# A change to a kernel

A Trainium2 kernel in Tile. Each change is traced through the code before it is run; then its result is given, and at the end why.

## The inputs

From the reference program:

~~~python
D_MODEL = 1024
BATCH = 1
SEQ = 1024
DEPTH = 1
GRID_W = 64
D_MIX = D_MODEL
D_CONV = D_MIX // 2
D_ATTN = D_MIX - D_CONV
HEAD_DIM = 64
N_HEADS = D_ATTN // HEAD_DIM
CONV_WIDTH = 31
NA_ROWS = 8
NA_COLS = 16
D_FF = -(-8 * D_MODEL // (3 * 256)) * 256
D_IN = 2 * D_CONV + 3 * D_ATTN
EPS = 1e-6
kernel_name = "hybrid_conformer_conv_neighbourhood_attn_block"
_drawn_inputs = setup_inputs
def setup_inputs(seed: int = 0) -> dict:
    key = jax.random.key(seed)
    ks = jax.random.split(key, 16)
    f32 = jnp.float32
    n = lambda k, shape, s: (jax.random.normal(k, shape, f32) * s).astype(f32)
    return {
        "x": n(ks[0], (BATCH, SEQ, D_MODEL), 1.0),
        "norm1_g": 1.0 + n(ks[1], (DEPTH, D_MODEL), 0.02),
        "w_in": n(ks[2], (DEPTH, D_MODEL, D_IN), D_MODEL ** -0.5),
        "q_norm_g": 1.0 + n(ks[3], (DEPTH, HEAD_DIM), 0.02),
        "k_norm_g": 1.0 + n(ks[4], (DEPTH, HEAD_DIM), 0.02),
        "rpb": n(ks[5], (DEPTH, N_HEADS, 2 * NA_ROWS - 1, 2 * NA_COLS - 1), 0.1),
        "dw_kernel": n(ks[6], (DEPTH, CONV_WIDTH, D_CONV), CONV_WIDTH ** -0.5),
        "dw_bias": n(ks[7], (DEPTH, D_CONV), 0.02),
        "conv_ln_g": 1.0 + n(ks[8], (DEPTH, D_CONV), 0.02),
        "conv_ln_b": n(ks[9], (DEPTH, D_CONV), 0.02),
        "w_out": n(ks[10], (DEPTH, D_MIX, D_MODEL), D_MIX ** -0.5),
        "norm2_g": 1.0 + n(ks[11], (DEPTH, D_MODEL), 0.02),
        "w_gate": n(ks[12], (DEPTH, D_MODEL, D_FF), D_MODEL ** -0.5),
        "w_up": n(ks[13], (DEPTH, D_MODEL, D_FF), D_MODEL ** -0.5),
        "w_down": n(ks[14], (DEPTH, D_FF, D_MODEL), D_FF ** -0.5),
    }
def setup_inputs(seed=0):
    import zlib
    import numpy as np
    out = dict(_drawn_inputs(seed))
    spreads = {}
    factors = {'norm1_g': 5.151,
     'q_norm_g': 8.0,
     'k_norm_g': 8.0,
     'rpb': 5.783,
     'dw_bias': 11.391,
     'conv_ln_g': 19.796,
     'conv_ln_b': 19.197,
     'norm2_g': 4.093}
    for name, (base, spread) in spreads.items():
        noise = np.random.default_rng([zlib.crc32(name.encode()), seed]).standard_normal(out[name].shape)
        drawn = base * np.exp(spread * noise) if base else spread * noise
        out[name] = __import__('jax').numpy.asarray(drawn.astype(out[name].dtype))
    for name, factor in factors.items():
        out[name] = (out[name] * factor).astype(out[name].dtype)
    return out
~~~

## The kernel

This version passes the check below. Parts that the changes do not touch are left out, as marked.

~~~python
import numpy as np
import concourse.bass as bass
import concourse.tile as tile
from concourse import bacc, bass_utils, mybir
F32 = mybir.dt.float32
F32R = mybir.dt.float32r
AF = mybir.ActivationFunctionType
OP = mybir.AluOpType
PSUM = bass.MemoryType.PSUM
P = 128
D = 1024
S = 1024
# ... lines 13 to 64 left out
def build(ctx, tc, a):
# ... lines 66 to 118 left out
    def want(src, name, dst, sub=(pool,)):
        chunks.append((src, name, dst, sub))
    def issue(queue=None):
        if pos[0] < len(chunks):
            src, name, _, _ = chunks[pos[0]]
# ... lines 124 to 131 left out
    def take(n=1, ahead=True):
        for _ in range(n):
# ... lines 134 to 136 left out
            _, _, dst, sub = chunks[i]
# ... lines 138 to 140 left out
            if ahead and pos[0] < i + 4:
# ... lines 142 to 158 left out
    def g_pair(name, into):
        def dst():
            hl = (G(name + "h", F32R), G(name + "l", F32R))
            into.append(hl)
            return hl
        return dst
    def quad(name, into):
        held, n = [], [0]
        def dst():
            if not held:
                held.append(H(name, F32R))
# ... lines 170 to 172 left out
            into.append(hl)
# ... lines 174 to 187 left out
    def wo_dst(d, k0):
        def dst():
            if (d, k0 // 4) == (1, 1):
                if not woq:
                    woq.append(H(f"wo{d}{k0}", F32R))
# ... lines 193 to 207 left out
    FIRST, SECOND, ALL = slice(0, 256), slice(256, 512), slice(0, 512)
# ... lines 209 to 211 left out
    def load_xt(h, kp, sl):
        if (h, kp) not in xr:
            xr[h, kp] = G(f"xt{h}{kp}").rearrange("p (k s) -> p k s", s=512)
        ks = slice(1, 2) if (h, kp, sl) == (0, 0, FIRST) else slice(0, 2)
        nc.sync.dma_start(xr[h, kp][:, ks, sl], a["xt"][h, kp][:, ks, sl])
# ... lines 217 to 241 left out
    for _ in range(9):
# ... lines 243 to 286 left out
    def r_rows(h):
        if not rb:
            rb.append(G("rb"))
# ... lines 290 to 306 left out
    def channel_sum(c):
        if c == 1:
            cs.append(G("cs"))
# ... lines 310 to 316 left out
    def conv_taps():
        for c in range(4):
# ... lines 319 to 329 left out
            for _ in range(2 * len(SIDE)):
# ... lines 331 to 336 left out
    def side_taps():
        for c in range(4):
# ... lines 339 to 342 left out
            aside.append([pa, False])
# ... lines 344 to 358 left out
    def pump(n):
        for _ in range(n):
# ... lines 361 to 397 left out
    TD, TQ = {"m6": 0, "m7": 1, "m5": 2, "m4": 3}, {"P5": 0, "P6": 1, "P7": 2, "P3": 3}
# ... lines 399 to 411 left out
        to, w = [rows_of_(sums_of[n][q], e) for q in (0, what)]
        return to[o:min(o + m, to.shape[0])], w[o:min(o + m, to.shape[0])]
    def first(count=1):
        for n, o in [firsts.pop(0) for _ in range(min(count, len(firsts)))]:
            nc.sync.dma_start(*piece(n, o, 1, 512, 128 if n < 4 else 160))
    def add(count=1):
        for n, o in [adds.pop(0) for _ in range(min(count, len(adds)))]:
# ... lines 419 to 424 left out
    def step(post=None, n_taps=4):
        todo = pend[:]
        pend.clear()
        if post is not None:
            pend.append(post)
# ... lines 430 to 435 left out
    def head_post(n, t, z, lag=7):
        def f(n_taps):
# ... lines 438 to 442 left out
            woven.append(lambda: head_T(n, t, zn))
        return f
    def glu_step(c, h, part, accs, extra=None):
# ... lines 446 to 460 left out
        def val(n_taps):
            if h == 0:
                u.append([G(f"u{c}"), False])
# ... lines 464 to 469 left out
    def bias_tables():
# ... lines 471 to 495 left out
        for ty in (0, 2, 1):
            aside_dma.extend(lambda ty=ty, j=j: run(ty, j) for j in range(16))
            for rh in range(2):
                aside_dma.append(lambda rh=rh, ty=ty: fill2(rh, ty))
# ... lines 500 to 502 left out
    def behind(n=6):
        for _ in range(n):
# ... lines 505 to 575 left out
    glu_step(0, 1, 1, accs, lambda _: r_rows(1))
# ... lines 577 to 648 left out
    def score_mm(i):
# ... lines 650 to 655 left out
        for hh in range(2):
# ... lines 657 to 659 left out
            out.append(s)
# ... lines 661 to 776 left out
    late_ps.append(ctx.enter_context(tc.tile_pool(name="psd", bufs=1, space=PSUM)))
# ... lines 778 to 798 left out
    def proj(m, h, ks, sel=None, every=1):
        out = cols(acc[m, h], sel)
        for n, k in enumerate(ks):
# ... lines 802 to 812 left out
    def conv_dev(h):
        sq = []
        for c in range(4):
            w = of(c, h)
            dve.scalar_tensor_tensor(w, cw["m", h], -1.0 / 512, w, OP.mult, OP.add)
            sq.append(ST(f"sd{h}{c}"))
# ... lines 819 to 857 left out
    def fill(m, *ks):
# ... lines 859 to 862 left out
        proj(m, 0, ks, OUTER)
# ... lines 864 to 996 left out
    ON_POOL = {("S3", 0), ("S3", 3), ("A22", 1), ("S4", 3), ("S1", 2), ("S1", 3), (3, 2), (3, 4),
               (4, 2), (4, 4), (5, 1), (0, "m4"), (0, "m5"), (1, "m6")}
    ON_DVE = {(3, "m3"), (3, "m7"), (2, "m5"), (4, "m3"), (4, "m5"), (4, "m7"), (5, "m5"), (5, "m6")}
    QUAD_DVE = {("m1", 6, "P1"), ("m2", 6, "P1"), ("m2", 8, "P1"), ("m1", 4, "P6"), ("m1", 8, "P6"), ("m2", 8, "P7")}
    TOK_POOL, TOK_DVE = {("m2", 1), ("m2", 3)}, {("m1", 2), ("m2", 2), ("m2", 4)}
# ... lines 1002 to 1012 left out
    ORDER = ("m1", "m6", "m7", "m2", "m5", "m4", "m3")
    ms = [m + h * QF for m in range(QF) for h in range(2)]
    products = [(i, p) for i0 in (0, 2) for p in ("m1", "m2") for i in (i0, i0 + 1)]
    products += [(i, p) for p in ("m7", "m4", "m6", "m5", "m3") for i in range(2)]
    PARTS = {"m1": {-7: ("P1", "P6"), -5: ("P2", "P5", "P7"), -3: ("P3", "P4")},
             "m2": {-1: ("P1", "P6"), 0: ("P2", "P5", "P7"), 2: ("P3", "P4")}}
    FIRST_I = {"m1": 4, "m2": 6}
    parted = lambda i, p: i >= FIRST_I.get(p, FB)
    products += [(i, p) for i in range(2, FB) for p in ORDER if not parted(i, p) and (i > 3 or p not in ("m1", "m2"))]
    starts = {i: products.index((i, "m6")) for i in range(2, FB, 2)}
    parts_at = {}
    for i, n0 in starts.items():
        for m, at_ in PARTS.items():
            for o, g in at_.items() if parted(i, m) else ():
                parts_at.setdefault(n0 + o, []).append((m, i, g))
    LEAD = {"load": 2, "P1": -2, "P6": -2, "P7": -2, "P4": -1}
    EARLY = [(i, p) for i0, ps_ in ((0, ("m1", "m2", "m7", "m4", "m6", "m5")), (2, ("m1", "m2")), (0, ("m3",))) for p in ps_
             for i in (i0, i0 + 1)]
    tasks = [(EARLY.index(ip) if ip in EARLY else n, ip) for n, ip in enumerate(products)]
    for n, gs in parts_at.items():
        for m, i, g in gs:
            tasks += [(n - LEAD[q] - 0.5, (m, i, q)) for q in (("load",) if "P1" in g else ()) + g if q in LEAD]
    tasks.sort(key=lambda w: w[0])
    quad, raw4, sum4 = {}, {}, {}
    def prep_part(m, i, p):
        j, o, sub = (m, i), 512 * (m == "m2"), dve if (m, i, p) in QUAD_DVE else pool
# ... lines 1039 to 1045 left out
        if p == "P1":
            quad[j, 0] = lr(G(f"qa{i}{m}", F32R))
            split(*quad[j, 0], w[:, :512], (sub,))
        elif p == "P6":
# ... lines 1050 to 1056 left out
        elif p == "P7":
# ... lines 1058 to 1065 left out
    def quarter_of(m, q):
        k, c = divmod(q, 2)
        k = 2 * k + HK * (m == "m2")
        return [w[:, k:k + 2, c * 256:c * 256 + 256] for w in h2]
    def tok_sum(m, n):
# ... lines 1071 to 1073 left out
        for k in range(2):
            x11, x12, x21, x22 = [xT[2 * q + k + HK * (m == "m2")][:, e:e + 256] for q in range(2) for e in (0, 256)]
# ... lines 1076 to 1086 left out
    TOK = {17: [(tok_split, "m1", 2)], 18: [(tok_split, "m1", 1)], 19: [(tok_split, "m1", 3)], 21: [(tok_split, "m1", 4)],
           31: [(tok_split, "m2", 3)], 33: [(tok_split, "m2", 1)], 34: [(tok_split, "m2", 2)], 37: [(tok_split, "m2", 4)]}
    def part(m, i, p):
        j = (m, i)
        if p == "P1":
            tmp4[j] = ST(f"qu{i}{m}"), {}
        t, banks = tmp4[j]
        w = {"P1": 0, "P2": 0, "P6": 1, "P5": 1, "P3": 1}.get(p, 2)
        if p in ("P1", "P6", "P7"):
            banks[w] = (tp if w == 2 else mm)(f"q{i}{w}{m}")
        acc = banks[w][:, :256]
        q, h = {"P1": (0, 0), "P2": (0, 1), "P5": (1, 0), "P6": (1, 1), "P7": (2, 0), "P3": (2, 1), "P4": (3, 0)}[p]
        l = [w[:, h * 256:h * 256 + 256] for w in quad[j, q]]
        n = {"P5": 1, "P6": 2, "P7": 3, "P4": 4}.get(p)
        r = tok4[m, n] if n else quarter_of(m, {"P1": 0, "P2": 2, "P3": 3}[p])
        for k in range(2):
            mac(acc, [w[:, k * P:(k + 1) * P] for w in l], [w[:, k] for w in r],
                k == 0 and p in ("P1", "P6", "P7"), k == 1)
        c1, u = t[:, :256], t[:, 256:]
        if p == "P2":
            if m == "m1":
# ... lines 1108 to 1110 left out
        to = gt if m == "m1" else sl
        o = {"P2": lambda: to[i][:, :256], "P3": lambda: to[i][:, 256:512], "P4": lambda: to[i + 1][:, :256],
             "P5": lambda: to[i + 1][:, 256:512], "P7": lambda: to[i + 1][:, 256:512], "P1": lambda: c1,
             "P6": lambda: u}[p]()
        r = gt[i + 1][:, 768:] if m == "m2" else o
        if p in ("P1", "P2"):
            act.copy(o, acc)
        else:
            dve.tensor_tensor(r if p == "P5" else o, acc, {"P4": u, "P7": r}.get(p, c1), OP.add)
        if m == "m2" and p in ("P3", "P4"):
            b = i + (p == "P4")
            dve.tensor_tensor(sl[b], sl[b], gt[b][:, :512], OP.add)
            act.activation(sl[b], sl[b], AF.Silu)
    def prep(n=1, upto=None):
        while tasks and (n > 0 if upto is None else tasks[0][0] <= upto):
# ... lines 1126 to 1131 left out
            if i > 3 and p == "m6":
                add()
            if i > 1 and p in ("m6", "m7"):
                t_sums(i, (1, 2) if p == "m6" else (3, 4))
            b = {"m1": (0, 0), "m2": (0, 1), "m3": (1, 1)}.get(p)
            m = {"m5": 0, "m6": 1, "m7": 2, "m4": 3}.get(p)
            src = lr(raw_gu[i, b[0]])[b[1]] if b else lr(tsum[i, m // 2])[m % 2]
            if i < 4 and p in ("m1", "m2"):
                top[i, p] = lr(tq_slot(("tqb", "tqc")[i // 2], i % 2 + 2 * (p == "m2"), F32R))
# ... lines 1141 to 1144 left out
            if p == ("m7" if i in (2, 3) or parted(i, "m2") else "m2"):
                load_gu(i + 2, 0)
            if p == "m3":
# ... lines 1148 to 1186 left out
    for kb, at_ in enumerate(((2, 0), (2, 3), (2, 6), (3, 1), (3, 4), (3, 7), (4, 3), (4, 7))):
        beside.setdefault(at_, []).append(lambda kb=kb: h2_one(kb))
    for m, h in units:
        part_ = CONV if (m, h) in acc else ATTN + CONV
        for n in range(KB):
            woven.append(lambda fs=beside.get((m if h else m - KB, n), ()): [f() for f in fs])
# ... lines 1193 to 1204 left out
            first(2)
        if h == 1 and m in (1, 2, 3, 4, 5, 6):
            prep(2)
    sop["A11"], sop["A12"] = ([[w[:, o + k] for k in range(HK)] for w in h2] for o in (0, HK))
    sd = dr.tile([QF, P, 7 * 512], F32, name="sd")
    LEFT = {"m1": "A11", "m2": "A12", "m3": "S4", "m4": "A22", "m5": "S1", "m6": "S2", "m7": "S3"}
    gt, bank, sl, u2, late = {}, {}, {}, {}, []
    def product(i, p):
        w = {"m1": "A", "m2": "A", "m7": "D", "m4": "D"}.get(p, "B")
        alone = p == "m2" and parted(i, "m1")
        first = p in ("m1", "m6", "m7") or alone
        if alone:
            if i % 2 == 0:
                pair_sl[0] = cx(f"A{i}"), cx(f"A{i + 1}")
            bank[i, w] = pair_sl[0][i % 2]
        elif first:
            bank[i, w] = (tp if w == "D" and i > 1 else mm)(f"{w}{i}")
        acc, (th, tl), s = bank[i, w], top.pop((i, p)), sop[LEFT[p]]
        for k in range(HK):
            mac(acc, [q[:, k * P:(k + 1) * P] for q in (th, tl)], [s[h][k] for h in range(2)],
                k == 0 and first, k == HK - 1)
            weave()
        return acc
    def gate2(i, acc):
        dve.tensor_tensor(acc, acc, u2[i], OP.add)
        act.activation(acc, acc, AF.Silu)
    def up2(i, r, acc):
        dve.tensor_tensor(r, acc, r, OP.mult)
        keep(i, 1, r)
    def evac(i, p, acc):
        if p == "m1":
            gt[i] = G(f"g{i}")
        l, r = lr(gt[i])
        if p == "m1":
            act.copy(l, acc)
        elif p == "m6":
            u2[i] = ST(f"u2{i}")
            dve.tensor_tensor(u2[i], acc, l, OP.add)
            if i < 2:
                gate2(i, bank[i, "D"])
        elif p == "m2":
            sl[i] = ST(f"sl{i}") if i < 4 else acc
            if parted(i, "m1"):
                dve.tensor_tensor(acc, acc, l, OP.add)
            act.activation(sl[i], acc, AF.Silu)
        elif p in ("m5", "m7"):
            dve.tensor_tensor(r, acc, l if p == "m7" else r, OP.add)
            if i < 2 and p == "m5":
                up2(i, r, bank[i, "D"])
        elif p == "m3":
            dve.tensor_tensor(l, acc, l, OP.add)
            late.append(lambda: (dve.tensor_tensor(l, sl[i], l, OP.mult), keep(i, 0, l)))
        elif i > 1:
            gate2(i, acc)
            late.append(lambda: up2(i, r, acc))
    kept = {}
    def keep(i, j, w):
        k, h = divmod(i, 2)
        kept[h, j] = w
        if (j, h) != (1, 0):
            c = {(0, 0): 4, (0, 1): 5, (1, 1): 6}[j, h]
            nc.sync.dma_start(sd[k][:, c * 512:(c + 1) * 512], w)
        seen.add((i, j))
        if all((2 * k + hh, jj) in seen for hh in range(2) for jj in range(2)):
            g11, g21, g12, g22 = kept[0, 0], kept[0, 1], kept[1, 0], kept[1, 1]
            q = [G(f"sd{k}{n}") for n in range(2)]
            (s1, s2), (s3, s4) = lr(q[0]), lr(q[1])
            def f(n):
                o, x, y = ((s1, g22, g21), (s2, s1, g11), (s3, g11, g21), (s4, g12, s2))[n]
                if n % 2:
                    dve.scalar_tensor_tensor(o, x, -1.0, y, OP.mult, OP.subtract)
                else:
                    dve.tensor_tensor(o, x, y, OP.subtract)
                if n in (1, 3):
                    nc.sync.dma_start(sd[k][:, n // 2 * 1024:n // 2 * 1024 + 1024], q[n // 2])
            extra.extend(lambda n=n: f(n) for n in range(4))
    seen, extra = set(), []
    LAST, NQ = QF - 1, 5
    COL = {"m1": 4, "m2": 5, "m6": 1, "m5": 0, "m7": 2, "m3": 3, "m4": 6}
    def mixed(m, others, text):
# ... lines 1285 to 1292 stand in the diff
        while n:
            if room < (2 if len(p) == 2 else 1):
                room, shelf = 4, entries[-1][0] + 1 if entries else 0
            m = min(n, room)
            entries.append((shelf, (p, k, 0) if len(p) == 2 else (p, k0, m)))
            k0, n, room = k0 + m, n - m, room - m
    single = [e for _, e in entries if not e[2]]
    sraw, wraw, blk, ops, om, left_on = {}, {}, {}, {}, {}, {}
    xq, sums = {}, {}
    def weights(p, k):
        return td[TD[p], k] if p in TD else {"m1": w11, "m2": w21, "m3": w22}[p][k]
    def load_entry(n):
        if n >= len(entries):
            return
        p, k, m = entry = entries[n][1]
        if m:
            src = tq if p[2:] in TQ else a["wq"]
            q = TQ[p[2:]] if p[2:] in TQ else {"P1": 0, "P2": 2, "P4": 3}[p[2:]]
            w = wraw[entry] = G(f"wf{n}")[:, :256 * m].rearrange("p (k s) -> p k s", s=256)
            nc.sync.dma_start(w, src[p[1] == "3", q, k:k + m].rearrange("k p s -> p k s"))
            return
        i = single.index(entry)
        if i % 2 == 0:
            sraw[i // 2], wraw[i // 2] = R(f"sr{n}"), G(f"wr{n}")
        nc.sync.dma_start(lr(sraw[i // 2])[i % 2], sd[k][:, COL[p] * 512:(COL[p] + 1) * 512])
        nc.sync.dma_start(lr(wraw[i // 2])[i % 2], weights(p, k))
    def quarters(m):
        xq[m] = H(f"x{m}").rearrange("p (q k s) -> p q k s", q=4, s=256), G(f"y{m}").rearrange("p (q s) -> p q s", q=4)
    def quarter_sums(m):
        sums[m] = [G(f"z{m}{n}").rearrange("p (k s) -> p k s", s=256) for n in (2, 3)] + [ST(f"z{m}")]
    def load_quarters(m, j, hs=(0, 1)):
        for h in hs:
            w = xq[m][0][:, 2 * h:2 * h + 2, j] if j < 4 else xq[m][1][:, 2 * h:2 * h + 2]
            nc.sync.dma_start(w, sd[j + 5 * h][:, COL[m] * 512:(COL[m] + 1) * 512].rearrange("p (c s) -> p c s", c=2))
    def parts_of(m, j4):
        x = [xq[m][1][:, q] if j4 else xq[m][0][:, q] for q in range(4)]
        return x + ([sums[m][2][:, o:o + 256] for o in (0, 256)] if j4 else sums[m][:2])
    def quarter_sum(m, n, j4):
        x11, x12, x21, x22, t2, t3 = parts_of(m, j4)
        o, l, q = ((t3, x22, x12), (x12, x12, x11), (t2, x22, x12), (t2, t2, x21))[n]
        dve.tensor_tensor(o, l, q, OP.subtract)
    def prep_entry(shelf, entry):
        p, k, n = entry
        if shelf not in blk:
            blk[shelf] = [H(f"op{shelf}", F32R), 0]
            left_on[shelf] = len([0 for w, _ in entries if w == shelf])
        w, o = blk[shelf]
        size = 1024 * (n or 2)
        blk[shelf][1] += size
        q = w[:, o:o + size].rearrange("p (w k s) -> p w k s", w=4, s=256 if n else 512)
        load_entry(n_prep[0] + 5)
        if n:
            m, part_ = p[:2], p[2:]
            i = {"P1": 0, "P2": 2, "P3": 3, "P4": 4, "P5": 1, "P6": 4, "P7": 5}[part_]
            for k0, k1 in ((k, min(k + n, 4)), (max(k, 4), k + n)):
                if k0 < k1:
                    x = parts_of(m, k0 == 4)[i]
                    x = x[:, k0:k1] if k0 < 4 else x[:, None]
                    split(q[:, 0, k0 - k:k1 - k], q[:, 1, k0 - k:k1 - k], x, (dve,))
            split(q[:, 2], q[:, 3], wraw.pop(entry), (dve,))
            if (part_, k + n) == ("P6", NQ):
                for j4 in range(2):
                    quarter_sum(m, 3, j4)
        else:
            q = q[:, :, 0]
            i = single.index(entry)
            for h, src in enumerate((sraw, wraw)):
                split(q[:, 2 * h], q[:, 2 * h + 1], lr(src[i // 2])[i % 2], (dve,))
        ops[entry] = q
# ... lines 1362 to 1371 stand in the diff
            if n_prep[0] == len(entries):
                return
            shelf, entry = entries[n_prep[0]]
            if shelf not in blk and sum(v > 0 for v in left_on.values()) == AHEAD:
                return
            prep_entry(shelf, entry)
            n_prep[0] += 1
    on_shelf = {e: s for s, e in entries}
    def used(entry):
        left_on[on_shelf[entry]] -= 1
    after = {1: lambda: (act.activation(warm, eps, AF.Silu), [norm2(k, 1) for k in range(HK)], lefts("S3", upto=2)),
             3: lambda: [left("S3", k, "split") for k in (2, 3)],
             4: lambda: lefts("A22", first=lambda k: norm2(k + HK, 1)),
             5: lambda: lefts("S2"),
             6: lambda: [left("S1", k, "sum cast") for k in range(HK)],
             7: lambda: left("S1", 0, "sub"),
             8: lambda: [left("S1", k, "sub") for k in (1, 2)],
             9: lambda: (left("S1", 3, "sub"), prep(), [tok_sum("m1", w) for w in (1, 2)]),
             10: lambda: (prep(), [left("S4", k, "sum cast") for k in range(HK)]),
             11: lambda: [left("S4", k, "sub") for k in (0, 1)],
             12: lambda: ([left("S4", k, "sub") for k in (2, 3)], prep(), tok_sum("m1", 3)),
             15: lambda: tok_sum("m1", 4),
             18: lambda: [tok_sum("m2", w) for w in (1, 3)],
             19: lambda: [tok_sum("m2", w) for w in (2, 4)]}
    prep(4)
    for n, (i, p) in enumerate(products):
        first()
        if n in (6, 10, 13):
            add()
        if n == 1:
            woven.extend([lambda: token_sums(1), lambda: None, lambda: None, lambda: token_rows(1)])
        pacc = product(i, p)
        evac(i, p, pacc)
        if n in after:
            after[n]()
        while late and p != "m4":
            late.pop(0)()
        due = extra and p in ("m2", "m5", "m7", "m6", "m3")[:5 if parted(i, "m2") else 4]
        if due and not parted(i, "m1"):
            extra.pop(0)()
        for m, i0, g in parts_at.get(n, ()):
            for q in g:
                part(m, i0, q)
        if n > 11:
            prep(upto=n + (4 if n > 14 else 6))
        if due and parted(i, "m1"):
            extra.pop(0)()
        for f, *w in TOK.get(n, ()):
            f(*w)
        if i == FB - 1 and p == "m7":
            for q in range(5):
                load_entry(q)
        if i == FB - 1 and p in ("m5", "m4", "m3"):
            prep_items(1 + (p == "m5"))
    while late:
        late.pop(0)()
    while extra:
        extra.pop(0)()
    GA = [mm(f"A{t}d") for t in range(4)]
    GB = [tp("B0d"), tp("B1d"), cx("B2d"), cx("B3d")]
    BANKS = {"m1": GA, "m2": GB, "m3": GA, "m6": GA, "m5": GA, "m7": GB, "m4": GB}
    PLACE = {"m2": (0, 0), "m3": (0, 1), "m4": (1, 0), "m7": (1, 1)}
    HOME = {"m2": ("m", 0), "m3": ("m", 2048), "m4": ("u", 0), "m7": ("u", 2048)}
    def home(p, t):
        w, o = HOME[p]
        return om[w][:, o + t * 512:o + t * 512 + 512]
    def load_res(p, t):
        tok, d = PLACE[p]
        nc.sync.dma_start(home(p, t), xd[4 * d + t][:, tok * 512:(tok + 1) * 512])
    def store(p, t, w, queue=None, o=0):
        tok, d = PLACE[p]
        o += tok * 512
        (queue or (nc.scalar if p == "m4" else nc.sync)).dma_start(a["out"][4 * d + t][:, o:o + w.shape[-1]], w)
    def finish(p, t):
        acc = BANKS[p][t]
        for to in {"m1": ("m2",), "m6": ("m4",), "m5": ("m7", "m3"), "m7": ("m7",), "m4": ("m4",)}[p]:
            w = home(to, t)
            dve.tensor_tensor(w, w, acc, OP.subtract if to in ("m7", "m3") else OP.add)
        if p == "m7" or p == "m4" and t < 3:
            store(p, t, home(p, t))
    def down(p, k, t):
        acc, q = BANKS[p][t], ops[p, k, 0]
        mac(acc, [q[:, 2 + h, t * P:(t + 1) * P] for h in range(2)], [q[:, h] for h in range(2)],
            k == 0 and p in ("m1", "m7"), k == LAST)
# ... lines 1456 to 1458 left out
        return w.rearrange("p (t s) -> p t s", t=2)
    def onto(m, r, c, w, minus=False, done=False):
        part_, o = HOME[m]
        v = quarter(om[part_][:, o:o + 2048], r, c)
        dve.tensor_tensor(v, v, plane(w), OP.subtract if minus != (m == "m3") else OP.add)
        if done:
            for t in range(2):
                store(m, 2 * r + t, v[:, t], None, c * 256)
    def fine(entry):
        p, k0, n = entry
        m, part_ = p[:2], p[2:]
        banks, q = BANKS[m], ops[entry]
        w = {"P1": 0, "P2": 0, "P6": 1, "P5": 1, "P3": 3}.get(part_, 2)
        for j in range(n):
            for t in range(2):
                mac(banks[w][:, t * 256:(t + 1) * 256], [q[:, 2 + h, j, t * P:(t + 1) * P] for h in range(2)],
                    [q[:, h, j] for h in range(2)], part_ in ("P1", "P6", "P7") and k0 + j == t == 0, False)
        used(entry)
        if k0 + n < NQ:
            return
        if part_ == "P1":
            om[m, 1] = ST(f"c1{m}")
            act.copy(om[m, 1], banks[0])
            onto(m, 0, 1, om[m, 1])
            onto(m, 1, 1, om[m, 1], True)
        elif part_ == "P6":
            om[m, 2] = ST(f"c2{m}")
            dve.tensor_tensor(om[m, 2], banks[1], om[m, 1], OP.subtract)
            onto(m, 1, 0, om[m, 2])
        elif part_ == "P7":
            onto(m, 1, 1, banks[2], True)
        elif part_ == "P5":
            onto(m, 0, 1, banks[1], True)
        elif part_ == "P2":
            onto(m, 0, 0, banks[0], done=True)
            rest(m, 1, 1, 0)
            onto(m, 1, 0, banks[1])
            used((m, LAST, 0))
        elif part_ == "P3":
            onto(m, 0, 1, banks[3], done=True)
        else:
            onto(m, 1, 0, banks[2], True, True)
    def rest(m, w, r, c):
        q = ops[m, LAST, 0]
        for t in range(2):
            o = r * 256 + t * P
            mac(BANKS[m][w][:, t * 256:(t + 1) * 256], [q[:, 2 + h, o:o + P] for h in range(2)],
                [q[:, h, c * 256:c * 256 + 256] for h in range(2)], t == 0 and (r, c) in ((0, 1), (1, 0)), False)
    def pair_end(p, tail=False):
        for ts in ((0,), (1,), (2,)) if tail else ((0,), (1,), (2, 3)):
            for t in ts:
                for k in (LAST - 1, LAST):
                    down(p, k, t)
            for t in ts:
                finish(p, t)
            if 2 in ts:
                for k in (LAST - 1, LAST):
                    used((p, k, 0))
            if 1 in ts or 3 in ts:
                prep_items(1)
            if tail and 1 in ts:
                finish(p, 3)
    for _, entry in entries:
        p, k, n = entry
        if n:
            fine(entry)
        elif p in ("m2", "m3"):
            rest(p, 0, 0, 0)
            rest(p, 3, 0, 1)
            rest(p, 1, 1, 1)
            onto(p, 1, 1, BANKS[p][1], done=True)
        elif k == LAST:
            pair_end(p, p == "m4")
        elif k < LAST - 1 and (p, k) not in (("m5", 0), ("m6", 0)):
            ahead = (p, k) in (("m5", 1), ("m6", 1))
            for k_, t in [(k_, t) for ts in ((0, 1), (2, 3)) for k_ in (0, 1) for t in ts] if ahead else [(k, t) for t in range(4)]:
                down(p, k_, t)
            for k_ in (0, 1) if ahead else (k,):
                used((p, k_, 0))
            if (p, k) == ("m1", 4):
# ... lines 1539 to 1550 stand in the diff
                    om["u"] = H("ou")
                for k_ in (0, 1) if ahead else (k,):
                    if k_ < 8:
                        load_res(("m4", "m7")[k_ // 4], k_ % 4)
            if p == "m5" and 0 < k < 5:
                load_res("m3", k - 1)
        prep_items(2)
    for half in range(2):
        acc, part_ = GA[half][:, :256], slice(half * 256, half * 256 + 256)
        for k in (LAST - 1, LAST):
            q = ops["m4", k, 0]
            mac(acc, [q[:, 2 + h, 3 * P:] for h in range(2)], [q[:, h, part_] for h in range(2)], k == LAST - 1, k == LAST)
        w = home("m4", 3)[:, part_]
        dve.tensor_tensor(w, acc, w, OP.add)
        store("m4", 3, w, (nc.scalar, nc.sync)[half], half * 256)
def kernel(**inputs):
    arrays = layout(inputs)
    nc = bacc.Bacc("TRN2", target_bir_lowering=False, num_devices=1, dynamic_dma_scratch_size=256)
    aps, ins = {}, {}
    for k, v in arrays.items():
        ins[f"in_{k}"] = v
        aps[k] = nc.dram_tensor(f"in_{k}", v.shape, mybir.dt.from_np(v.dtype), kind="ExternalInput").ap()
    aps["out"] = nc.dram_tensor("out_0_dram", (KB, P, S), F32, kind="ExternalOutput").ap()
    with tile.TileContext(nc) as tc:
        body(tc, aps)
    r = bass_utils.run_bass_kernel_spmd(nc, [ins], core_ids=[0])
    out = r.results[0]["out_0_dram"].reshape(D, 2, 4, 16, 8)
    return np.ascontiguousarray(out.transpose(1, 4, 2, 3, 0)).reshape(1, S, D)
~~~

## The check

Each version is built for the chip and then run in the instruction-level simulator with its race detector on. The run must end, and the outputs must be finite and agree with the reference within bounds. A version can fail by a data race, a semaphore race, a deadlock, NaN or inf, wrong values, a read of memory that it has not written, or a refusal by the build. The simulator fills memory that was never written with NaN and refuses most reads of bytes that still belong to an earlier tile. Tile gives a tile its slot at its first write; tiles of one tag take their slots in the order in which the code first writes them, while other ready work may be reordered; a deadlock over slots is found when the kernel is built.

## Change 1, to the kernel above

~~~diff
--- before.py
+++ after.py
@@ -1285,8 +1285,8 @@
         left = [(p, k) for p in others for k in range(QF)]
         return [left.pop(0) if w == "." else (m, LAST) if w == "L" else (m + w, NQ) for w in text.split()]
     stream = [("m1", k) for k in range(QF)]
-    stream += mixed("m2", ("m6", "m5"), ". . . . . P1 . . . . P6 . .  . . P7 . . P5 . L . P2 . . P3 . P4 . .")
-    stream += mixed("m3", ("m7", "m4"), ". . . . . P1 . . . . P6 . . P7 . . P5 . L . P2 . . P3 . P4 . . . .")
+    stream += mixed("m2", ("m6", "m5"), ". . . . . P1 . . . . P6 . .  . . P7 . P5 . L . P2 . P3 . P4 . . . .")
+    stream += mixed("m3", ("m7", "m4"), ". . . . . . . P1 . . P6 . . P7 . . P5 L . P2 . P3 . . P4 . . . . .")
     entries, room = [], 0
     for p, k in stream:
         k0, n = 0, 2 if len(p) == 2 else k
@@ -1362,10 +1362,11 @@
         for f, *w in beside_prep.get((p, k), ()) if not n else ():
             f(*w)
     beside_prep = {(p, 4): [(quarter_sums, m)] for m, p in (("m2", "m6"), ("m3", "m7"))}
-    for m, p in (("m2", "m6"), ("m3", "m7")):
+    for m, p, ks in (("m2", "m6", (5, 6, 7, 8)), ("m3", "m7", (7, 7, 8, 8))):
         for n in range(3):
-            beside_prep.setdefault((p, 5 + n), []).append((quarter_sum, m, n, False))
-            beside_prep.setdefault((p, 8), []).append((quarter_sum, m, n, True))
+            beside_prep.setdefault((p, ks[n]), []).append((quarter_sum, m, n, False))
+        for n in range(3):
+            beside_prep.setdefault((p, ks[3]), []).append((quarter_sum, m, n, True))
     n_prep, AHEAD = [0], 4
     def prep_items(n):
         for _ in range(n):
@@ -1539,12 +1540,12 @@
                 om["m"] = H("om")
             if p == "m1" and 4 < k < 9:
                 load_res("m2", k - 5)
-            if p in ("m1", "m5"):
+            if (p, k) in (("m1", 0), ("m5", 4)):
                 m = {"m1": "m2", "m5": "m3"}[p]
-                if m not in xq:
-                    quarters(m)
-                    due = [(m, j, (h,)) for h in range(2) for j in range(5)]
-                for _ in range(3 if ahead else 2 if k == 0 else 1):
+                quarters(m)
+                due = [(m, j, (h,)) for h in range(2) for j in range(5)]
+            for _ in range(1 + ((p, k) == ("m1", 0))):
+                if due:
                     load_quarters(*due.pop(0))
             if p == "m6":
                 if k == 1:
~~~

### Trace

**Step 1. The hunks in order.**
- Hunk 1 rewrites the two `mixed` texts, which changes the order of `entries`, their packing on shelves, and the points at which they are prepared. It touches the `op{shelf}` tiles and banks GA and GB.
- Hunk 2 moves the m3 sums. `quarter_sum` n=0 and 1 go to the prep of ("m7", 7), n=2 to ("m7", 8), and the three j4 sums stay at ("m7", 8). It touches `xm3`, `ym3` and `zm3*`.
- Hunk 3 moves `quarters("m3")` from ("m5", 1) to ("m5", 4). Loads are now popped one per entry of the general branch (two at ("m1", 0)), whatever `p` is.

**Step 2. Do the texts still hold every entry?**
D_FF is 2816, which is 22 blocks, so QF = 11, LAST = 10 and `left` holds 22 items. The dots of the new m2 text are 5+4+4+1+1+1+1+1+4 = 22. Those of the new m3 text are 7+2+2+2+0+1+1+2+5 = 22. Nothing is dropped.

**Step 3. Does the order of the parts keep the accumulation flags right?**
Both texts give P1, P6, P7, P5, L, P2, P3, P4. Bank 3 is begun by `rest(p, 3, 0, 1)` at L, with `t == 0 and (r, c) in ((0, 1), (1, 0))`, before P3 adds to it. Bank 1 is read by `onto(m, 0, 1, banks[1], True)` at P5 before L adds `rest(p, 1, 1, 1)`, and it is begun again at P2. For m3 the neighbours m7 and m4 sit in GB while m3 sits in GA. The flags hold.

**Step 4. Do the sums come in the right order for their readers?**
n=0 makes t3 from the old x12, n=1 rewrites x12, and n=2 makes t2 from the new x12. Keys 7, 7, 8 keep this order, and the j4 loop at key 8 is again 0, 1, 2. In the m3 text, m7 7 and m7 8 stand before P6, so t2 exists before the P6 prep and t3 before the P7 prep. The sums are ordered properly against their readers; their sources remain to be checked.

**Step 5. The m2 loads.**
At ("m1", 0), `range(1 + True)` pops two, and m1 1 to 8 pop one each, for ten in all. The m6 entries and m5 1 to 3 find `due` empty. The m2 quarters are complete by m1 8. The first m2 reader, P1a, is prepared in the pair end at m1 10: live shelves stop it until `used` frees m1 8,9. This part closes.

**Step 6. The m3 loads, with numbers.**
`due = [(m, j, (h,)) for h in range(2) for j in range(5)]` puts h=0, j=0..4 first and h=1, j=0..4 after.
- m5 4, 5, 6, 7, 8 pop h=0, j=0, 1, 2, 3, 4.
- m5 9 and 10 are outside `k < LAST - 1`, and parts never enter this branch.
- m7 0, 1, 2, 3 pop h=1, j=0, 1, 2, 3.
- m7 4 pops h=1, j=4, the tenth load. It alone writes `xq["m3"][1][:, 2:4]`, the j4 halves of x21 and x22 in `ym3`.

The question is whether the prep of ("m7", 8) is emitted after the main loop handles m7 4.

**Step 7. Shelves, four units each, a pair entry taking two.**
S0 to S4 hold m1 0..9; S5 holds m1 10 and m6 0; S6 and S7 hold m6 1..4. S8 holds P1(4); S9 holds P1(1) and m6 5; S10 holds m6 6,7; S11 holds m6 8 and P6(2); S12 holds P6(3).
S13 holds m6 9,10; S14 holds m5 0,1; S15 holds P7(4); S16 holds P7(1), m5 2 and P5(1); S17 holds P5(4); S18 holds m5 3 and L.
S19 holds m5 4 and P2(2); S20 holds P2(3); S21 holds m5 5 and P3(2); S22 holds P3(3); S23 holds m5 6 and P4(2); S24 holds P4(3).
S25 holds m5 7,8; S26 holds m5 9,10; S27 holds m7 0,1; S28 holds m7 2,3; S29 holds m7 4,5; S30 holds m7 6 and P1(2); S31 holds P1(3); S32 holds m7 7,8.

**Step 8. Prep against use.**
The gate is `if shelf not in blk and sum(v > 0 for v in left_on.values()) == AHEAD`, with AHEAD = 4 and `prep_items(2)` after each entry.
- A first trip: four items are ready at the start (S0, S1). m1 0, 1 and 2 bring S2, S3 and S4, and then the gate binds.
- A middle trip: after P5's last piece S18 to S21 are live. P2's end frees S20 and, through `used((m, LAST, 0))`, S18, so S23 opens. m5 5 opens S24, P3's first piece opens S25, and its second piece opens S26.
- P4's pieces open S27 and S28. m5 8 frees S25 and opens S29 (m7 4,5), leaving S26 to S29 live.
- The m5 10 pair end frees S26. `prep_items(1)` prepares m7 6 on S30, then P1's first piece follows on the same shelf. S27 to S30 are live, so S31 is held.
- m7 0: S27 still holds one entry, so nothing opens.
- m7 1: S27 is freed and P1's second piece opens S31. S28 to S31 are live, so S32 is held.
- m7 2: blocked.
- m7 3: S28 is freed, leaving S29, S30 and S31. S32 opens, and `prep_items(2)` prepares both m7 7 and m7 8.

No entry is used before it is prepared on this path.

**Step 9. The P1 reads of m3.**
P1 reads only x11, from h=0. Its first piece is prepared after the m5 10 pair end and its second at m7 1. The h=0 loads ended at m5 8. These reads are covered.

**Step 10. The sums at m7 3.**
The prep of m7 7 runs n=0 and n=1 on j=0..3. The h=1, j=3 load was popped in the same m7 3 turn, before `prep_items(2)`, so x22 for j=0..3 is written. The prep of m7 8 then runs n=2 for j=0..3, which is also covered.
It next runs `quarter_sum("m3", 0, True)`, with `x = [xq[m][1][:, q] if j4 ...]` and (t3, x22, x12). x22 is `xq["m3"][1][:, 3]`. Nine loads have been popped, and the tenth, which writes those bytes, comes only at m7 4, the next turn. n=2 reads the same x22.
In program order the vector read precedes any write of these 256 columns, so Tile has no earlier write to wait for. It can only place the later load behind the read. The bytes hold either an earlier G tile's data or the fill value.

**Step 11. The remaining places.**
`quarters("m3")` now takes its H tile while `xm2` is still needed by P3 and P4, which was also true at ("m5", 1). The H and G helpers and their buffer counts are in left-out lines, so the slot total is not formed. `due` is set at ("m1", 0), the first entry, before its first test. `load_res` is untouched.

**Step 12. Weighing.**
The fault in step 10 follows from the emission order alone and holds on every schedule: the j4 sum reads the x22 quarter of `ym3` one entry before its load is issued. The forecast is that the run stops on that read. Wrong values or NaN further on would come only after it. A slot deadlock is merely possible, from unseen lines.

Verdict before the run: it reads memory that it has not written, or goes out of bounds (chance of passing: 4 in 100).

### Result

The version read memory that it had not written, or went out of bounds.

~~~text
RuntimeError: Attempt to read data for sbuf tensor ym3_8915 (id: 926) accessed memory that's potentially conflicting with
  - sd101_8105 (line 77, 
~~~

## Trying a fix

Step 10 found this fault. The message's `ym3` is the G tile of `quarters("m3")`, and `sd101` is an earlier G tile from `keep`; the rest is cut. A repair can issue load ten by m7 3, and an extra pop at m7 0 leaves every tile's first write in place.

~~~diff
--- before.py
+++ after.py
@@ -1545,5 +1545,5 @@
                 quarters(m)
                 due = [(m, j, (h,)) for h in range(2) for j in range(5)]
-            for _ in range(1 + ((p, k) == ("m1", 0))):
+            for _ in range(1 + ((p, k) in (("m1", 0), ("m7", 0)))):
                 if due:
                     load_quarters(*due.pop(0))
~~~

m5 4 to 8 still issue five loads; m7 0 now issues two and m7 1, 2 and 3 one each. The tenth thus precedes `prep_items(2)` of the m7 3 turn, where the j4 sums first run. `xm3` and `ym3` already hold their slots, so the order of first writes, which passed the build, stays. The m2 loads are unchanged. What remains is a later fault that this read hid. Chance of passing: 90 in 100.

The patched version passed the check.

The run confirms the order: with two loads popped at m7 0, all ten are issued by the m7 3 turn, before the j4 sums are emitted. It was not run on a chip. The patch cures the fault and keeps all three hunks, none tested alone. It gives up one load per entry for m3 (the change already popped two at m1 0): h=1, j=1 to 4 each go one entry sooner. By the count, an extra pop at m7 1, 2 or 3 would serve too.

## Why change 1 failed

The deciding rule is in the check: the simulator refuses most reads of bytes that still belong to an earlier tile, this vector read among them. The earlier kernel was protected by popping three loads at m5 1 and one at each of m5 2 to 8, so all ten were issued before any m7 entry.

By the code a chip would be harmed too: the sum would take stale bytes into t3 and t2 (not run).

The trace in hindsight. Step 10 decided it, on the load count of step 6 and the shelf walk of steps 7 and 8. One detail of step 11 is false: "`xm2` is still needed by P3 and P4". P4 takes index 4 of `parts_of`, which is t2 in the `zm2` tiles, so of the two only P3, which reads x22, still needs `xm2` at ("m5", 4). The verdict does not rest on it.

The result settles step 10's either-or: the bytes belonged to an earlier tile. Step 11 left the slot total open because the helpers H and G are in left-out lines. The patched version keeps `quarters("m3")` at ("m5", 4) and builds, so the possible deadlock of step 12 is not there.

To carry over. When loads are spread over loop turns and their consumer is prepared ahead of use, count the loads issued by the turn in which the preparation is emitted, here m7 3 for m7 8, and find the load that writes each operand's last slice.
